# A change to a kernel

A Trainium2 kernel in raw Bass. Each change is traced through the code before it is run; then its result is given, and at the end why.

## The inputs

From the reference program:

~~~python
D_MODEL = 2048
BATCH = 1
SEQ = 128
DEPTH = 2
DEC_BATCH = 1
DEC_SEQ = 256
PAST_LEN = 128
GRID_W = 64
HEAD_DIM = 128
A_Q_HEADS = 8
A_KV_HEADS = 2
B_HEADS = 8
A_WIDTH = A_Q_HEADS * HEAD_DIM
A_KV_WIDTH = A_KV_HEADS * HEAD_DIM
B_WIDTH = B_HEADS * HEAD_DIM
L0_WIDTH = A_WIDTH + B_WIDTH
L0_IN = A_WIDTH + 2 * A_KV_WIDTH + 3 * B_WIDTH + L0_WIDTH
NA_WIN_H = 8
NA_WIN_W = 16
MLA_HEADS = 16
Q_LORA = 512
KV_LORA = 512
QK_NOPE = 128
QK_ROPE = 64
V_DIM = 128
L1_WIDTH = MLA_HEADS * V_DIM
L1_IN = Q_LORA + KV_LORA + QK_ROPE + L1_WIDTH
Q_BLOCK = 128
ROPE_THETA = 10000.0
EPS = 1e-6
NEG_INF = -1e30
kernel_name = 'hybrid_diffusion_prefix_step'
_drawn_inputs = setup_inputs
def setup_inputs(seed: int = 0) -> dict:
    key = jax.random.key(seed)
    ks = jax.random.split(key, 28)
    f32 = jnp.float32
    def nrm(k, shape, scale=1.0):
        return jax.random.normal(k, shape, f32) * scale
    def gain(k, n):
        return 1.0 + 0.05 * jax.random.normal(k, (n,), f32)
    D = D_MODEL
    return {
        'x_prompt': nrm(ks[0], (BATCH, SEQ, D)),
        'x_sample': nrm(ks[1], (DEC_BATCH, DEC_SEQ, D)),
        'cache_l0_a_k': nrm(ks[2], (DEC_BATCH, PAST_LEN, A_KV_HEADS, HEAD_DIM)),
        'cache_l0_a_v': nrm(ks[3], (DEC_BATCH, PAST_LEN, A_KV_HEADS, HEAD_DIM)),
        'cache_l0_b_k': nrm(ks[4], (DEC_BATCH, PAST_LEN, B_HEADS, HEAD_DIM)),
        'cache_l0_b_v': nrm(ks[5], (DEC_BATCH, PAST_LEN, B_HEADS, HEAD_DIM)),
        'cache_l1_ckv': nrm(ks[6], (DEC_BATCH, PAST_LEN, KV_LORA)),
        'cache_l1_krope': nrm(ks[7], (DEC_BATCH, PAST_LEN, QK_ROPE)),
        'c': nrm(ks[8], (DEC_BATCH, D)),
        'c_ctx': nrm(ks[9], (D,)),
        'l0_norm': gain(ks[10], D),
        'l0_ada_w': nrm(ks[11], (D, 3 * D), 0.5 * D ** -0.5),
        'l0_ada_b': nrm(ks[12], (3 * D,), 0.02),
        'l0_w_in': nrm(ks[13], (D, L0_IN), D ** -0.5),
        'l0_q_norm': gain(ks[14], HEAD_DIM),
        'l0_k_norm': gain(ks[15], HEAD_DIM),
        'l0_rpb': nrm(ks[16], (B_HEADS, 2 * NA_WIN_H - 1, 2 * NA_WIN_W - 1), 0.2),
        'l0_w_out': nrm(ks[17], (L0_WIDTH, D), L0_WIDTH ** -0.5),
        'l1_norm': gain(ks[18], D),
        'l1_ada_w': nrm(ks[19], (D, 3 * D), 0.5 * D ** -0.5),
        'l1_ada_b': nrm(ks[20], (3 * D,), 0.02),
        'l1_w_in': nrm(ks[21], (D, L1_IN), D ** -0.5),
        'l1_q_a_norm': gain(ks[22], Q_LORA),
        'l1_w_q_b': nrm(ks[23], (Q_LORA, MLA_HEADS * (QK_NOPE + QK_ROPE)), Q_LORA ** -0.5),
        'l1_kv_a_norm': gain(ks[24], KV_LORA),
        'l1_w_kv_b': nrm(ks[25], (KV_LORA, MLA_HEADS * (QK_NOPE + V_DIM)), KV_LORA ** -0.5),
        'l1_w_out': nrm(ks[26], (L1_WIDTH, D), L1_WIDTH ** -0.5),
        'final_norm': gain(ks[27], D),
    }
def setup_inputs(seed=0):
    import zlib
    import numpy as np
    out = dict(_drawn_inputs(seed))
    spreads = {}
    factors = {'cache_l0_a_k': 8.0,
     'cache_l0_a_v': 8.0,
     'cache_l0_b_k': 38.88,
     'cache_l0_b_v': 32.144,
     'cache_l1_ckv': 5.829,
     'cache_l1_krope': 8.0,
     'l0_q_norm': 8.0,
     'l0_rpb': 64.0,
     'l1_q_a_norm': 8.0,
     'l1_w_q_b': 2.676}
    for name, (base, spread) in spreads.items():
        noise = np.random.default_rng([zlib.crc32(name.encode()), seed]).standard_normal(out[name].shape)
        drawn = base * np.exp(spread * noise) if base else spread * noise
        out[name] = __import__('jax').numpy.asarray(drawn.astype(out[name].dtype))
    for name, factor in factors.items():
        out[name] = (out[name] * factor).astype(out[name].dtype)
    return out
~~~

## The kernel

This version passes the check below. Parts that the changes do not touch are left out, as marked.

~~~python
from contextlib import ExitStack
import numpy as np
import concourse.bass as bass
from concourse import mybir
F32 = mybir.dt.float32
F32R = mybir.dt.float32r
ALU = mybir.AluOpType
ACT = mybir.ActivationFunctionType
X = mybir.AxisListType.X
P = 128
D = 2048
KT = D // P
CH = 512
NT = 3
TOK = NT * P
KEYS = 4 * P
KEY_TILE = [0, 2, 3]
GRID_W = 64
WIN = 16
HEAD = 128
ROPE = 64
SLOT = 1024
# ... lines 23 to 28 stand in the diff
SC1 = (HEAD + ROPE) ** -0.5
GROUP = 4
UNITS = GROUP * NT
PAIR_SLOTS = 4
PAIR_EVAC = 6
PAIR_UNITS = 2 * NT
N_A, N_B, N_OUT, N_GATE, N_H = 2, 2, D // CH, D // CH, 4
W_KV = 0
W_QA = W_KV + SPC
W_A = W_QA + SPC
# ... lines 39 to 46 left out
M_KV = 0
M_QA = M_KV + NT
M_A = M_QA + NT
M_B = M_A + N_A * 2 * NT
# ... lines 51 to 53 left out
M_G = M_KR + 1
M_H = M_G + N_GATE * NT
M_O1 = M_H + N_H * 2 * PAIR_EVAC
M_END = M_O1 + N_OUT * NT
# ... lines 58 to 70 stand in the diff
X_QN = X_KROW + 1
X_CKV = X_QN + 4
X_KR = X_CKV + 4
X_U1 = X_KR + 1
# ... lines 75 to 77 left out
N_UB = N_UA + N_A * UNITS
N_UH = N_UB + N_B * UNITS
RES_0, ROWS_0 = 1, 1
# ... lines 81 to 83 left out
class At:
    def __init__(self, fixed, turn=None, per=0):
        self.fixed, self.turn, self.per = fixed, turn, per
    def plus(self, k):
        return At(self.fixed + k, self.turn, self.per)
    def count(self, off=0):
        c = self.fixed + off
        return c if self.turn is None else self.turn * self.per + c
    def ring(self, n):
        assert self.per % n == 0
        return self.fixed % n
    def lap(self, n):
        c = self.fixed // n
        return c if self.turn is None else self.turn * (self.per // n) + c
# ... lines 98 to 101 left out
def need(eng, sem, at, off=0):
    if at.turn is None:
        if at.fixed + off > 0:
            eng.wait_ge(sem, at.fixed + off)
    else:
        assert at.fixed + off > 0
        eng.wait_ge(sem, at.count(off))
def landed(eng, sems, at):
    n = len(sems)
    lap = at.lap(n)
    eng.wait_ge(sems[at.ring(n)], lap * 16 + 16)
# ... lines 113 to 119 left out
        self.before = Pair(index - 1, turn) if index > 0 else None
# ... lines 121 to 123 left out
class Chain:
    def __init__(self, eng, sem):
        self.eng, self.sem, self.at, self.k = eng, sem, At(0), 0
    def add(self, ins):
        ins.then_inc(self.sem, 1)
        self.k += 1
    def sync(self):
        self.eng.wait_ge(self.sem, self.at.count(self.k))
    def enter(self, turn, per):
        self.at, self.k = At(self.at.fixed + self.k, turn, per), 0
    def leave(self, turns):
        assert self.k == self.at.per, (self.k, self.at.per)
        self.at, self.k = At(self.at.fixed + turns * self.k), 0
# ... lines 137 to 140 left out
def build(nc, t_in, t_out):
    ctx = ExitStack()
    with ctx:
        top = [(nc.sbuf_base + 63) // 64 * 64]
        def sb(name, shape, dt=F32, at=None):
            size = int(np.prod(shape[1:])) * 4
            offset = top[0] if at is None else at
# ... lines 148 to 161 left out
        ada = sb("ada", [P, ADA_RING, SLOT])
# ... lines 163 to 174 left out
        v4 = sb("v4", [P, 4, CH])
        prob = sb("prob", [P, 3, 3 * P])
        probT = sb("probT", [P, 2, 3 * P])
        rows = sb("rows", [P, 6, CH])
# ... lines 179 to 193 left out
        vecT = sb("vecT", [P, 4, KT])
        half_tanh = sb("half_tanh", [P, 2, KT])
        silu_c = sb("silu_c", [P, KT, 32])
        mod = sb("mod", [P, 2, 2, KT])
# ... lines 198 to 202 left out
        stage = [st[:, 0], st[:, 1]]
# ... lines 204 to 207 left out
        G = [bank(f"gemm{i}") for i in range(3)]
        AD = bank("ada_bank")
        S = [bank("scores0"), bank("scores1")]
        TB = bank("turned")
        OB = bank("attended")
        BX = [S[0], S[1], TB, OB]
        PAIR_BANKS = G + [AD]
        raw_in = [sem(f"raw_in{i}") for i in range(RAW_RING)]
        ada_in = [sem(f"ada_in{i}") for i in range(ADA_RING)]
        hi_ready = sem("hi_ready")
        lo_ready = sem("lo_ready")
        w_used = sem("w_used")
        ada_used = sem("ada_used")
        rows_free = sem("rows_free")
        mm_done = sem("mm_done")
        evac = sem("evac")
        t_done = sem("t_done"); t_free = sem("t_free")
        x_done = sem("x_done"); x_free = sem("x_free")
# ... lines 226 to 230 left out
        ss_ready = sem("ss_ready"); ms_ready = sem("ms_ready"); rstd_ready = sem("rstd_ready")
# ... lines 232 to 235 left out
        const_in = sem("const_in"); vec_in = sem("vec_in"); rows_in = sem("rows_in")
        set_up = sem("set_up")
        kvn_ready = sem("kvn_ready"); qn_ready = sem("qn_ready"); group_copied = sem("group_copied")
# ... lines 239 to 243 left out
        res_done = sem("res_done"); x1_out = sem("x1_out"); y_ready = sem("y_ready")
# ... lines 245 to 259 left out
        def _(sp):
            def load_w(w):
                need(sp, lo_ready, w, 1 - RAW_RING)
                r = w.ring(RAW_RING)
                sp.dma_start(w_raw[:, r, :], t_in["w_all"][w.count()])\
                    .then_inc(raw_in[r], 16)
            def load_ada(a):
# ... lines 267 to 291 stand in the diff
                    for half in range(2):
                        load_ada(At(2 * HALVES + 2 * j + half, i, HALVES))
            for i in range(N_B):
                for j in range((4 if i < N_B - 1 else 3) * SPC):
                    load_w(At(W_B + i * 4 * SPC + j))
# ... lines 297 to 315 left out
        def _(pe):
            def product(out, pairs):
                last = None
                for n, ((ahi, alo), (bhi, blo)) in enumerate(pairs):
                    pe.matmul(out, alo, bhi, start=(n == 0), stop=False)
                    pe.matmul(out, ahi, blo, start=False, stop=False)
                    last = pe.matmul(out, ahi, bhi, start=False, stop=(n == len(pairs) - 1))
# ... lines 323 to 329 stand in the diff
                    pe.wait_ge(made[0], made[1] + KPS * (j + 1))
# ... lines 331 to 346 stand in the diff
            def ada_k(a, k, third):
                if k == 0:
                    need(pe, rows_free, third)
                for half in range(2):
                    at = a.plus(2 * k + half)
                    landed(pe, ada_in, at)
                    r = at.ring(ADA_RING)
                    for gg in range(2):
                        g = 2 * half + gg
                        last = pe.matmul(AD[32 * g:32 * g + 32, :], silu_c[:, k, :],
# ... lines 357 to 362 stand in the diff
                                        ident[0:height, 0:height])
                return last
            def turn_out(x, parts, width=P, height=P):
                need(pe, x_free, x, 1 - len(BX))
                turn(BX[x.ring(len(BX))], parts, width, height).then_inc(x_done, 1)
            def turn_in(tau, parts):
                need(pe, t_free, tau)
                turn(TB, parts).then_inc(t_done, 1)
# ... lines 371 to 383 left out
            def score(n, h, t, kh, latent=False):
# ... lines 385 to 388 left out
                last = pe.matmul(s[:, 0:width], qT[:, h, t * P:(t + 1) * P], kT[:, kh, keys],
                                 start=True, stop=not latent)
                if latent:
                    last = pe.matmul(s[:, 0:width], q_turned[:, h, t * P:(t + 1) * P],
                                     krT[:, keys], start=False, stop=True)
                last.then_inc(s_done, 1)
# ... lines 395 to 398 left out
            def attend(n, t, tau, values):
# ... lines 400 to 403 left out
                for b, kt in enumerate(tiles):
                    last = pe.matmul(out, probT[:, n.ring(2), b * P:(b + 1) * P], values(kt),
                                     start=(b == 0), stop=(b == len(tiles) - 1))
                last.then_inc(pv_done, 1)
            pe.wait_ge(vec_in, 80)
# ... lines 409 to 427 stand in the diff
                    if j == SPC - 1:
                        need(pe, t_free, tau, 2)
# ... lines 430 to 436 stand in the diff
                    if j >= 4:
                        h = j - 4
                        if h == 0:
                            need(pe, qn_ready, At(NT, i, NT))
# ... lines 441 to 443 left out
                for n in range(UNITS):
                    prob_turn(n0.plus(n), n % NT, tau.plus(1 + GROUP + n))
                    if n + 2 < UNITS:
                        if (n + 2) % NT == 0:
                            need(pe, t_free, tau, 2 + (n + 2) // NT)
                        score(n0.plus(n + 2), (n + 2) // NT, (n + 2) % NT, 0)
                    if n > 0:
# ... lines 451 to 457 stand in the diff
                tau, n0 = At(T_B + i * T_B_PER), At(N_UB + i * UNITS)
                for j in range(3 * SPC):
                    if j == 3 * SPC - 1:
                        need(pe, t_free, tau, 2 * GROUP)
                        score(n0, 0, 0, 0)
# ... lines 463 to 469 stand in the diff
                        turn_in(tau.plus(h), token_blocks(stage[0], h * P))
                    if SPC + 1 <= j < SPC + 5:
                        h = j - SPC - 1
                        need(pe, evac, m, NT)
# ... lines 474 to 481 left out
                for n in range(UNITS):
# ... lines 483 to 486 left out
                        attend_b(n - 1)
                    for j in beside(n) if i < N_B - 1 else []:
                        chunk_slot(At(w0 + 3 * SPC + j), j, m.plus(3 * NT))
                attend_b(UNITS - 1)
# ... lines 491 to 497 stand in the diff
                for j in range(SPC):
                    chunk_slot(At(W_O0 + SPC + j, i, SPC), j, At(M_O0 + NT, i, NT))
            turned_chunk(X_X1, W_QL, M_QL, (hlo, KT), xn_ready)
# ... lines 501 to 504 left out
            whi = w_hi[:, w.ring(SPLIT_RING), :].rearrange("p (k n) -> p k n", k=KT)
            wlo = w_lo[:, w.ring(SPLIT_RING), :].rearrange("p (k n) -> p k n", k=KT)
            product(AD[0:ROPE, 0:TOK], [((whi[:, k], wlo[:, k]), (act_hi[:, k, :], act_lo[:, k, :]))
                                        for k in range(KT)]).then_inc(w_used, 1)
            pe.wait_ge(evac, M_KR + 1)
# ... lines 510 to 513 left out
            pe.wait_ge(qn_ready, N_A * NT + NT)
            pe.wait_ge(kvn_ready, 2)
# ... lines 516 to 525 left out
            pe.wait_ge(x_free, X_U1)
            def pair_product(g, c):
                w, s_ = g.w.plus(c // 2), c // 2
# ... lines 529 to 532 left out
                if c < NT and g.before is None:
                    pe.wait_ge(evac, M_H - NT + 1 + c)
# ... lines 535 to 540 left out
                bank_ = PAIR_BANKS[c % 4]
                if c < 4:
                    cols = slice((c % 2) * P, (c % 2 + 1) * P)
                    last = product(bank_[:, 0:TOK], [((hi_[:, k, cols], lo_[:, k, cols]),
                                                      (qn_hi[:, k], qn_lo[:, k])) for k in range(4)])
                elif c < 6:
                    cols = slice((c - 4) * P, (c - 3) * P)
                    last = product(bank_[:], [((hi_[:, k, cols], lo_[:, k, cols]),
                                               (ckv_hi[:, k], ckv_lo[:, k])) for k in range(4)])
                else:
                    for n in range(2):
                        kt = 2 * (c - 6) + n
                        rows_t = slice(kt * P, (kt + 1) * P)
                        last = product(bank_[:, 2 * P * n:2 * P * (n + 1)],
# ... lines 555 to 597 left out
            pe.wait_ge(t_free, T_H + N_H * T_H_PER)
# ... lines 599 to 603 left out
        def _(act):
            copy = lambda out, in_, scale=1.0: act.activation(out, in_, ACT.Copy, scale=scale)
            def split_hi(w, width=SLOT):
                landed(act, raw_in, w)
                need(act, w_used, w, 1 - SPLIT_RING)
                copy(w_hi[:, w.ring(SPLIT_RING), 0:width], w_raw[:, w.ring(RAW_RING), 0:width])\
                    .then_inc(hi_ready, 1)
            def act_high(k, base):
                if base == 0:
                    act.wait_ge(h_ready, k + 1)
                else:
                    act.wait_ge(x_free, X_X1 + k + 1)
                copy(act_hi[:, k, :], act_f[:, k, :]).then_inc(hhi, 1)
            def turned_high(x, out, width):
                need(act, x_done, x, 1)
                copy(out, BX[x.ring(len(BX))][:, 0:width]).then_inc(xhi, 1)
            def tile_done(m, w, t):
                if t < NT - 1:
# ... lines 622 to 631 stand in the diff
                    copy(u[:, t, at_(col, CH)], G[t][:], 0.5)
                    act.activation(stage[1][:, t, :], G[t][:], ACT.Tanh, scale=0.5).then_inc(evac, 1)
            def exponent(n, t):
                width = P if t == 0 else 3 * P
# ... lines 636 to 638 left out
                act.activation(prob[:, n.ring(3), 0:width], S[n.ring(2)][:, 0:width], ACT.Exp,
                               bias=nmax[:, n.ring(4):n.ring(4) + 1],
                               accum_out=rsum[:, n.ring(4):n.ring(4) + 1]).then_inc(p_ready, 1)
            def square_sums(rows_, sizes, at, width, before):
                for t, tile in enumerate(sizes):
                    if before + t > 0:
                        act.wait_ge(ss_ready, before + t)
                    act.activation(stage_flat[:, 0:width], rows_[:, tile, 0:width], ACT.Square,
                                   accum_out=ss[:, at + t:at + t + 1]).then_inc(ss_ready, 1)
            act.dma_start(u[:, 0, :], t_in["x_prompt"][0]).then_inc(x_in[0], 16)
# ... lines 649 to 651 left out
            act.wait_ge(x_free, X_VEC + 1)
            act.activation(half_tanh[:], vecT[:, 0:2, :], ACT.Tanh, scale=0.5).then_inc(tanh_ready, 1)
            for t in range(NT):
                act.wait_ge(x_in[t], 16)
# ... lines 656 to 677 stand in the diff
                    w = At(W_A + j, i, 2 * SPC)
# ... lines 679 to 689 stand in the diff
                        copy(k_group, v4[:, :, bass.ds(i * HEAD, HEAD)]).then_inc(group_copied, 1)
                        copy(v_group, v4[:, :, bass.ds(i * HEAD + 2 * HEAD, HEAD)])\
                            .then_inc(group_copied, 1)
                    if j == SPC - 1:
# ... lines 694 to 708 left out
            for i in range(N_B):
                m, tau = At(M_B + i * 4 * NT), At(T_B + i * T_B_PER)
# ... lines 711 to 808 left out
            def pair_out(g, c):
# ... lines 810 to 813 left out
                bank_, h = PAIR_BANKS[c % 4], 2 * g.parity
# ... lines 815 to 843 left out
        def _(dve):
            own = Chain(dve, v_own)
            def split_lo(w, width=SLOT):
                need(dve, hi_ready, w, 1)
                r = w.ring(SPLIT_RING)
                dve.tensor_tensor(w_lo[:, r, 0:width], w_raw[:, w.ring(RAW_RING), 0:width],
                                  w_hi[:, r, 0:width].bitcast(F32), ALU.subtract).then_inc(lo_ready, 1)
            def modulate(k, base):
                for v, cols in ((0, slice(0, P)), (1, slice(P, TOK))):
                    last = dve.tensor_scalar(act_f[:, k, cols], act_f[:, k, cols], mod[:, 1, v, k:k + 1],
                                             mod[:, 0, v, k:k + 1], ALU.mult, ALU.add)
                last.then_inc(h_ready, 1)
            def modulate_turned(k):
                dve.wait_ge(x_done, X_X1 + k + 1)
                for v, cols in ((0, slice(0, P)), (1, slice(P, TOK))):
                    last = dve.tensor_scalar(act_f[:, k, cols], BX[(X_X1 + k) % 4][:, cols],
                                             mod[:, 1, v, k:k + 1], mod[:, 0, v, k:k + 1],
                                             ALU.mult, ALU.add)
                last.then_inc(x_free, 1)
            def act_low(k, base):
                dve.wait_ge(hhi, base + k + 1)
                dve.tensor_tensor(act_lo[:, k, :], act_f[:, k, :], act_hi[:, k, :].bitcast(F32),
                                  ALU.subtract).then_inc(hlo, 1)
            def tokens_turned(first):
                for k in range(KT):
                    dve.wait_ge(x_done, first + k + 1)
                    dve.tensor_copy(act_f[:, k, :], BX[(first + k) % 4][:, 0:TOK]).then_inc(x_free, 1)
            def modulation(first, third, gain):
                for which in range(2):
                    x = first + which
                    dve.wait_ge(x_done, x + 1)
                    for v in range(2):
                        part = BX[x % 4][:].rearrange("p (j g q) -> p q g j", j=4, g=4)[:, v]
                        out = mod[:, which, v, :].rearrange("p (g j) -> p g j", g=4)
                        if which == 0:
                            ins = dve.tensor_copy(out, part)
                        else:
                            ins = dve.scalar_tensor_tensor(
                                out=out, in0=part, scalar=1.0,
                                in1=vecT[:, gain, :].rearrange("p (g j) -> p g j", g=4),
                                op0=ALU.add, op1=ALU.mult)
                        if v == 0:
                            own.add(ins)
# ... lines 887 to 892 stand in the diff
                    if third_at.turn is not None else rows[:, third_at.fixed, :]
                dve.tensor_tensor(rows_at, AD[:], rows_at, ALU.add).then_inc(rows_free, 1)
            powers = [0, None, 0]
            def root(turn, base, width, inverse, at=0):
                own.sync()
                dve.tensor_scalar(ms[:, 0:width], ss[:, at:at + width], inverse, EPS, ALU.mult, ALU.add)\
                    .then_inc(ms_ready, 1)
                need(dve, rstd_ready, At(base + 1, turn, 1) if turn is not None else At(base + 1))
            def normalise_tokens(power):
                dve.wait_ge(ss_ready, SS_AT[power])
# ... lines 903 to 912 left out
            def rotate(x, heads, width, cos, sin, done=None):
# ... lines 914 to 924 left out
                last = dve.tensor_tensor(x, x, swapped[:, 0:heads * width].rearrange("p (h d) -> p h d", h=heads),
# ... lines 926 to 962 left out
            def finish_gate(m, gates, col):
                for t in range(NT):
                    need(dve, evac, m.plus(t), 1)
                    at = u[:, t, at_(col, CH)]
                    dve.scalar_tensor_tensor(out=at, in0=stage[1][:, t, :], scalar=1.0, in1=at,
                                             op0=ALU.add, op1=ALU.mult).then_inc(gate_done, 1)
                need(dve, gate_done, gates, NT)
            def turned_low(x, hi, out, width, high_at):
                dve.wait_ge(xhi, high_at + 1)
                dve.tensor_tensor(out, BX[x % 4][:, 0:width], hi.bitcast(F32), ALU.subtract)\
                    .then_inc(x_free, 1)
# ... lines 974 to 980 left out
            def key_norms():
                dve.wait_ge(ss_ready, 2 * NT)
                dve.wait_ge(const_in, CONSTS * 16)
                own.add(dve.tensor_scalar(gain_q[:], gain_q[:], SC0, None, ALU.mult))
                for t in range(NT):
                    own.add(dve.reduce_sum(ss[:, 2 * t:2 * t + 2],
                                           stage[1][:, t, 0:2 * HEAD].rearrange("p (h d) -> p h d", h=2), X))
                root(None, 1, 2 * NT, 1.0 / HEAD)
                for t in range(NT):
                    x = v4[:, KEY_TILE[t], 0:2 * HEAD].rearrange("p (h d) -> p h d", h=2)
                    head_norm(x, 2, 2 * t, gain_k)
                    if t > 0:
                        rotate(x, 2, HEAD, cos0[:, t - 1, :], sin0[:, t - 1, :])
                dve.memset(ms[:, 15:16], 1.0).then_inc(kvn_ready, 1)
            def residual(i, col):
# ... lines 996 to 999 left out
                for t in range(NT):
                    dve.tensor_tensor(u[:, t, at_(col, CH)], stage[0][:, t, :], stage[1][:, t, :],
                                      ALU.add).then_inc(res_done, 1)
            dve.memset(silu_c[:], 0.0).then_inc(set_up, 1)
            dve.memset(mhalf[:], -0.5).then_inc(set_up, 1)
# ... lines 1005 to 1011 stand in the diff
                    columns += 1
            dve.wait_ge(set_up, 3)
            dve.wait_ge(x_done, X_VEC + 1)
            dve.tensor_copy(vecT[:].rearrange("p a k -> p (a k)"), BX[X_VEC % 4][:, 0:4 * KT])\
                .then_inc(x_free, 1)
# ... lines 1017 to 1020 left out
            dve.tensor_scalar(silu_c[:, :, 0:2].rearrange("p k v -> p v k"), half_tanh[:], 0.5, None,
                              ALU.mult).then_inc(silu_ready, 1)
            normalise_tokens(0)
# ... lines 1024 to 1051 stand in the diff
                for j in range(SPC):
                    if j == 1:
                        need(dve, ss_ready, At(3 * NT, i, NT))
                        own.add(dve.reduce_sum(ss[:, 0:NT * GROUP],
# ... lines 1056 to 1091 left out
            for i in range(N_B):
                m, tau = At(M_B + i * 4 * NT), At(T_B + i * T_B_PER)
# ... lines 1094 to 1133 left out
            for c in range(N_OUT):
                for t in range(NT):
                    part = u[:, t, c * CH:(c + 1) * CH]
# ... lines 1137 to 1226 left out
            dve.wait_ge(evac, M_O1 + NT)
# ... lines 1228 to 1244 left out
            for t in range(NT):
                dve.scalar_tensor_tensor(out=u[:, t, :], in0=u[:, t, :], scalar=rstd[:, t:t + 1],
                                         in1=fnorm[:], op0=ALU.mult, op1=ALU.mult).then_inc(y_ready, 1)
        @block.gpsimd
        def _(pool):
            def power(at):
                need(pool, ms_ready, at, 1)
                pool.tensor_tensor(rstd[:], ms[:], mhalf[:], ALU.pow).then_inc(rstd_ready, 1)
            def to_all(out, vector, sem_):
                pool.dma_start(out, spread_rows(vector)).then_inc(sem_, 16)
            def spread_rows(vector):
                return bass.AP(vector.tensor, vector.offset, [[0, P]] + [list(d) for d in vector.ap])
            for name, tile in (("cos0", cos0), ("sin0", sin0), ("cos1", cos1), ("sin1", sin1),
                               ("mask", mask)):
# ... lines 1259 to 1270 stand in the diff
                .then_inc(cache_in, 16)
            pool.wait_ge(set_up, 3)
            power(At(0))
            rpb = t_in["l0_rpb"]
# ... lines 1275 to 1296 stand in the diff
            kb = t_out["b_k"][0].rearrange("t h d -> t (h d)")
            vb = t_out["b_v"][0].rearrange("t h d -> t (h d)")
            pool.wait_ge(side_out, 32)
            for i in range(N_B):
# ... lines 1301 to 1304 left out
                pool.dma_start(kcache[:], kc[:, bass.ds(i * CH, CH)]).then_inc(kc_in, 16)
                pool.dma_start(v4[:, 1, :], vc[:, bass.ds(i * CH, CH)]).then_inc(vc_in, 16)
                pool.dma_start(bias[:].rearrange("p h q r c -> p (h q) (r c)"),
                               bias_dram.rearrange("h (q p) n -> p (h q) n", p=P)
                               [:, bass.ds(i * 2 * GROUP, 2 * GROUP), :]).then_inc(bias_in, 16)
# ... lines 1310 to 1312 left out
                    .then_inc(bias_ready, 1)
                need(pool, evac, m, NT)
                pool.dma_start(kb[:, bass.ds(i * CH, CH)], stage[1][:, 0, :]).then_inc(kb_out, 16)
                need(pool, evac, m, 2 * NT)
# ... lines 1317 to 1323 stand in the diff
                pool.wait_ge(grow_out, 32 * (layer + 1))
                for v in range(2):
                    to_all(gate_bc[:, v, :], gate_dram[layer, v], gbc_in)
            pool.wait_ge(o_done, N_UH)
# ... lines 1328 to 1330 left out
            pool.dma_start(rope_q[:], t_in["rope_q"]).then_inc(gain_in, 16)
            for i in range(N_OUT):
                need(pool, res_done, At(RES_0 + i * NT))
                cols = bass.ds(i * CH, CH)
                pool.dma_start(stage[1][:, 0, :], t_in["x_prompt"][0][:, cols]).then_inc(res_in, 16)
# ... lines 1336 to 1341 left out
            pool.wait_ge(vb_out, N_B * 16)
            pool.dma_start(v4[:, 1, :], t_in["cache_l1_ckv"][0]).then_inc(lc_in, 16)
            pool.dma_start(krows[:, 1, 0, :], t_in["cache_l1_krope"][0]).then_inc(lc_in, 16)
            power(At(3 + N_A))
            pool.wait_ge(kvn_ready, 2)
            pool.dma_start(t_out["ckv"][0], v4[:, 0, :]).then_inc(side_out, 16)
# ... lines 1348 to 1350 left out
            for i in range(N_OUT):
                need(pool, res_done, At(RES_0 + (N_OUT + i) * NT))
                pool.dma_start(stage[1], x1_dram[:, :, bass.ds(i * CH, CH)]).then_inc(res_in, 16)
# ... lines 1354 to 1362 left out
            pool.wait_ge(kb_out, N_B * 16)
            pool.wait_ge(vb_out, N_B * 16)
# ... lines 1365 to 1370 left out
def slots(w, columns):
    out = []
    for c in columns:
        part = w[:, c:c + CH].reshape(KT // KPS, KPS, P, CH)
        out.append(part.transpose(0, 2, 1, 3).reshape(KT // KPS, P, SLOT))
    return out
def lay_out(x):
# ... lines 1378 to 1394 left out
    q = np.concatenate([q, q[..., HEAD + partner]], -1).transpose(2, 1, 0, 3)
    kv = f["l1_w_kv_b"].reshape(4, P, 8, 2, 2, HEAD).transpose(2, 4, 1, 0, 3, 5)
    heads = np.concatenate([q.reshape(8, 2, P, SLOT), kv.reshape(8, 2, P, SLOT)], 1)
    parts.append(heads.reshape(8 * PAIR_SLOTS, P, SLOT))
# ... lines 1399 to 1406 stand in the diff
    for n, width in ((0, HEAD), (1, ROPE)):
        a = width // 2
        inv = (1.0 / (np.float32(10000.0) ** (np.arange(a // 2, dtype=np.float32) * np.float32(2.0) / np.float32(a)))).astype(np.float32)
        angles = [(np.float32(1) * pos.astype(np.float32))[:, None] * inv for pos in (token // GRID_W, token % GRID_W)]
# ... lines 1411 to 1430 left out
def kernel(**inputs):
# ... lines 1432 to 1434 left out
    arrays = lay_out(inputs)
    t_in = {n: nc.dram_tensor(f"in_{n}", a.shape, F32, kind="ExternalInput").ap()
# ... lines 1437 to 1441 left out
~~~

## The check

Each version is built for the chip and then run in the instruction-level simulator with its race detector on. The run must end, and the outputs must be finite and agree with the reference within bounds. A version can fail by a data race, a semaphore race, a deadlock, NaN or inf, wrong values, a read of memory that it has not written, or a refusal by the build. The simulator fills memory that was never written with NaN and refuses most reads of bytes that still belong to an earlier tile.

## Change 1, to the kernel above

~~~diff
--- before.py
+++ after.py
@@ -23,6 +23,7 @@
 SPC = KT * CH // SLOT
 KPS = SLOT // CH
 RAW_RING, SPLIT_RING, ADA_RING = 4, 2, 8
+QUARTERS, KPQ = D // CH, CH // P
 HALVES = 2 * KT
 EPS = 1e-6
 SC0 = HEAD ** -0.5
@@ -58,13 +59,13 @@
 T_A_PER = 1 + GROUP + UNITS
 T_B_PER = 2 * GROUP + UNITS
 T_H_PER = UNITS
-T_A = 1
+T_M = 1
+T_A = T_M + QUARTERS
 T_B = T_A + N_A * T_A_PER
 T_H = T_B + N_B * T_B_PER
 X_VEC = 0
 X_X0 = X_VEC + 1
-X_MOD0 = X_X0 + KT
-X_U0 = X_MOD0 + 2
+X_U0 = X_X0 + KT
 X_MOD1 = X_U0 + KT
 X_X1 = X_MOD1 + 2
 X_KROW = X_X1 + KT
@@ -267,25 +268,23 @@
                 need(sp, ada_used, a, 1 - ADA_RING)
                 r = a.ring(ADA_RING)
                 sp.dma_start(ada[:, r, :], t_in["ada_all"][a.count()]).then_inc(ada_in[r], 16)
-            first = 2 * HALVES - 2 * ADA_RING
             for n, name in enumerate(("c_ctx", "c", "l0_norm", "l1_norm")):
                 src = t_in[name]
                 src = src[0] if name == "c" else src
                 sp.dma_start(vec[KT * n:KT * n + KT, :], src.rearrange("(k p) -> k p", p=P))\
                     .then_inc(vec_in, 16)
             sp.dma_start(ident[:], t_in["ident"]).then_inc(vec_in, 16)
-            for j in range(ADA_RING):
+            for j in range(KT - 4):
                 load_ada(At(j))
-            with sp.Fori(0, first // ADA_RING - 1) as i:
-                for j in range(ADA_RING):
-                    load_ada(At(ADA_RING + j, i, ADA_RING))
             for j in range(RAW_RING):
                 load_w(At(W_KV + j))
-            with sp.Fori(0, 2) as i:
-                for j in range(ADA_RING):
-                    load_ada(At(first + j, i, ADA_RING))
-            for j in range(RAW_RING, 2 * SPC):
-                load_w(At(W_KV + j))
+            for j in range(KT - 4, KT):
+                load_ada(At(j))
+            with sp.Fori(0, QUARTERS - 1) as i:
+                for j in range(RAW_RING):
+                    for k in range(4):
+                        load_ada(At(KT + 4 * j + k, i, KT))
+                    load_w(At(W_KV + RAW_RING + j, i, RAW_RING))
             with sp.Fori(0, N_A) as i:
                 for j in range(2 * SPC):
                     load_w(At(W_A + j, i, 2 * SPC))
@@ -323,7 +322,7 @@
                 return last
             def split_pair(hi, lo, *index):
                 return hi[index], lo[index]
-            def chunk_slot(w, j, m, made=None):
+            def chunk_slot(w, j, m, made=None, banks=None):
                 r = w.ring(SPLIT_RING)
                 need(pe, lo_ready, w, 1)
                 if made is not None:
@@ -331,16 +330,17 @@
                 whi = w_hi[:, r, :].rearrange("p (k n) -> p k n", k=KPS)
                 wlo = w_lo[:, r, :].rearrange("p (k n) -> p k n", k=KPS)
                 for t in range(NT):
-                    if j == 0:
+                    if j == 0 and banks is None:
                         need(pe, evac, m.plus(t), 1 - NT)
+                    bank_ = (banks or G)[t]
                     rows_t = slice(t * P, (t + 1) * P)
                     for kk in range(KPS):
                         k = KPS * j + kk
                         first, end = (k == 0), (k == KT - 1)
                         ahi, alo = act_hi[:, k, rows_t], act_lo[:, k, rows_t]
-                        pe.matmul(G[t][:], alo, whi[:, kk], start=first, stop=False)
-                        pe.matmul(G[t][:], ahi, wlo[:, kk], start=False, stop=False)
-                        last = pe.matmul(G[t][:], ahi, whi[:, kk], start=False, stop=end)
+                        pe.matmul(bank_[:], alo, whi[:, kk], start=first, stop=False)
+                        pe.matmul(bank_[:], ahi, wlo[:, kk], start=False, stop=False)
+                        last = pe.matmul(bank_[:], ahi, whi[:, kk], start=False, stop=end)
                     if j == SPC - 1 and t < NT - 1:
                         last.then_inc(mm_done, 1)
                 last.then_inc(w_used, 1)
@@ -357,6 +357,16 @@
                                          ada[:, r, gg * CH:(gg + 1) * CH],
                                          start=(k == 0), stop=(k == KT - 1), tile_position=(0, 32 * g))
                     last.then_inc(ada_used, 1)
+            def ada_quarter(q, k):
+                if k == 0:
+                    pe.wait_ge(rows_free, ROWS_0 + q)
+                at = At(KT * q + k)
+                landed(pe, ada_in, at)
+                for g in range(4):
+                    last = pe.matmul(AD[32 * g:32 * g + 32, 0:CH // 2], silu_c[:, k, :],
+                                     ada[:, at.ring(ADA_RING), g * CH // 2:(g + 1) * CH // 2],
+                                     start=(k == 0), stop=(k == KT - 1), tile_position=(0, 32 * g))
+                last.then_inc(ada_used, 1)
             def turn(bank_, parts, width=P, height=P):
                 for n, part in enumerate(parts):
                     last = pe.transpose(bank_[0:width, n * height:(n + 1) * height], part,
@@ -409,19 +419,20 @@
             turn_out(At(X_VEC), [vec[0:4 * KT, :]], P, 4 * KT)
             pe.wait_ge(silu_ready, 1)
             for k in range(KT):
-                ada_k(At(0), k, At(ROWS_0))
+                ada_quarter(0, k)
             pe.wait_ge(xn_ready, NT)
             for k in range(KT):
                 turn_out(At(X_X0 + k), token_blocks(u, k * P))
-            for k in range(KT):
-                ada_k(At(HALVES), k, At(ROWS_0 + 1))
-            pe.wait_ge(rows_free, ROWS_0 + 2)
-            for which in range(2):
-                turn_out(At(X_MOD0 + which), [rows[:, which, j * P:(j + 1) * P] for j in range(4)])
-            for j in range(SPC):
-                chunk_slot(At(W_KV + j), j, At(M_KV), (hlo, 0))
-            for j in range(SPC):
-                chunk_slot(At(W_QA + j), j, At(M_QA))
+            for q in range(QUARTERS):
+                pe.wait_ge(rows_free, ROWS_0 + q + 1)
+                turn_in(At(T_M + q), [rows[:, q // 2, (q % 2) * CH // 2 + j * P:(q % 2) * CH // 2 + (j + 1) * P]
+                                      for j in range(2)])
+                for s_ in range(4):
+                    if q + 1 < QUARTERS:
+                        for k in range(4):
+                            ada_quarter(q + 1, 4 * s_ + k)
+                    c, j = s_ // 2, 2 * q + s_ % 2
+                    chunk_slot(At(W_KV + 4 * q + s_), j, At((M_KV, M_QA)[c]), (hlo, 0), (G, [S[0], S[1], OB])[c])
             with pe.Fori(0, N_A) as i:
                 m, tau, n0 = At(M_A, i, 2 * NT), At(T_A, i, T_A_PER), At(N_UA, i, UNITS)
                 for j in range(SPC):
@@ -430,7 +441,7 @@
                         score(n0, 0, 0, 0)
                         score(n0.plus(1), 0, 1, 0)
                     chunk_slot(At(W_A + j, i, 2 * SPC), j, m)
-                    ada_k(At(2 * HALVES, i, HALVES), j, At(ROWS_0 + 2, i, 1))
+                    ada_k(At(2 * HALVES, i, HALVES), j, At(ROWS_0 + QUARTERS, i, 1))
                     if j == 2:
                         need(pe, group_copied, At(2, i, 2))
                         turn_in(tau, [k_group[:, kt, :] for kt in range(4)])
@@ -451,7 +462,7 @@
                         attend_a(n - 1)
                     for j in beside(n):
                         chunk_slot(At(W_A + SPC + j, i, 2 * SPC), j, m.plus(NT))
-                        ada_k(At(2 * HALVES, i, HALVES), SPC + j, At(ROWS_0 + 2, i, 1))
+                        ada_k(At(2 * HALVES, i, HALVES), SPC + j, At(ROWS_0 + QUARTERS, i, 1))
                 attend_a(UNITS - 1)
             for i in range(N_B):
                 w0, m = W_B + i * 4 * SPC, At(M_B + i * 4 * NT)
@@ -463,7 +474,7 @@
                         score(n0.plus(1), 0, 1, 0)
                     chunk_slot(At(w0 + j), j % SPC, m.plus(NT * (j // SPC)))
                     for k in ada_beside(j):
-                        ada_k(At((2 + N_A + i) * HALVES), k, At(ROWS_0 + 2 + N_A + i))
+                        ada_k(At((2 + N_A + i) * HALVES), k, At(ROWS_0 + QUARTERS + N_A + i))
                     if 1 <= j < 5:
                         h = j - 1
                         need(pe, evac, m)
@@ -491,7 +502,7 @@
             pe.wait_ge(o_done, N_UH)
             pe.wait_ge(t_free, T_H)
             turned_chunk(X_U0, W_O0, M_O0, (x_free, X_U0))
-            pe.wait_ge(rows_free, ROWS_0 + 6)
+            pe.wait_ge(rows_free, ROWS_0 + QUARTERS + 4)
             for which in range(2):
                 turn_out(At(X_MOD1 + which), [rows[:, 3 + which, j * P:(j + 1) * P] for j in range(4)])
             with pe.Fori(0, N_OUT - 1) as i:
@@ -622,10 +633,10 @@
                     need(act, mm_done, finished(m), t + 1)
                 else:
                     need(act, w_used, w, 1)
-            def evacuate(m, w, outs, scale=1.0):
+            def evacuate(m, w, outs, scale=1.0, banks=G):
                 for t, out in enumerate(outs):
                     tile_done(m, w, t)
-                    copy(out, G[t][:], scale).then_inc(evac, 1)
+                    copy(out, banks[t][:], scale).then_inc(evac, 1)
             def evacuate_gate(m, w, col, tiles=range(NT)):
                 for t in tiles:
                     tile_done(m, w, t)
@@ -656,22 +667,21 @@
                 square_sums(u, [t], t, D, t)
             split_hi(At(0))
             split_hi(At(1))
-            act_high(0, 0)
-            act_high(1, 0)
-            for j in range(SPC):
-                for k in range(2 * j + 2, min(2 * j + 4, KT)):
+            for q in range(QUARTERS):
+                for k in range(KPQ * q, KPQ * (q + 1)):
                     act_high(k, 0)
-                if j == SPC - 1:
-                    evacuate(At(M_KV), At(W_KV + j), [v4[:, kt, :] for kt in KEY_TILE])
-                split_hi(At(W_KV + j + 2))
-            act.wait_ge(evac, NT)
-            for t in range(NT):
-                act.activation(stage[1][:, t, 0:2 * HEAD], v4[:, KEY_TILE[t], 0:2 * HEAD], ACT.Square)\
-                    .then_inc(ss_ready, 1)
-            for j in range(SPC):
-                if j == SPC - 1:
-                    evacuate(At(M_QA), At(W_QA + j), [stage[0][:, t, :] for t in range(NT)])
-                split_hi(At(W_QA + j + 2))
+                for w in range(4 * q, 4 * q + 4):
+                    if w == 2 * SPC - 3:
+                        evacuate(At(M_KV), At(w), [v4[:, kt, :] for kt in KEY_TILE])
+                    if w == 2 * SPC - 2:
+                        act.wait_ge(evac, NT)
+                        for t in range(NT):
+                            act.activation(stage[1][:, t, 0:2 * HEAD], v4[:, KEY_TILE[t], 0:2 * HEAD],
+                                           ACT.Square).then_inc(ss_ready, 1)
+                    if w == 2 * SPC - 1:
+                        evacuate(At(M_QA), At(w), [stage[0][:, t, :] for t in range(NT)],
+                                 banks=[S[0], S[1], OB])
+                    split_hi(At(w + 2))
             with act.Fori(0, N_A) as i:
                 m, tau, n0 = At(M_A, i, 2 * NT), At(T_A, i, T_A_PER), At(N_UA, i, UNITS)
                 for j in range(SPC):
@@ -679,11 +689,12 @@
                     if j == 0:
                         need(act, evac, m)
                         need(act, o_done, n0)
-                        act.wait_ge(kvn_ready, 1)
+                        act.wait_ge(ms_ready, 2)
                         for t in range(NT):
                             act.activation(stage[1][:, t, :], stage[0][:, t, :], ACT.Square)\
                                 .then_inc(ss_ready, 1)
                     if j == 1:
+                        act.wait_ge(kvn_ready, 1)
                         act.wait_ge(cache_in, 32)
                         need(act, t_done, tau)
                         need(act, pv_done, n0)
@@ -887,6 +898,31 @@
                     ins.then_inc(x_free, 1)
                 dve.wait_ge(x_free, first + 2)
                 own.sync()
+            def modulation_quarter(q):
+                tau = At(T_M + q)
+                need(dve, t_done, tau, 1)
+                for which in range(2):
+                    for v in range(2):
+                        part = TB[:, 0:CH // 2].rearrange("p (j g q) -> p q g j", j=2, g=4)\
+                            [:, v, 2 * which:2 * which + 2]
+                        out = mod[:, which, v, KPQ * q:KPQ * (q + 1)].rearrange("p (g j) -> p g j", g=2)
+                        if which == 0:
+                            own.add(dve.tensor_copy(out, part))
+                        else:
+                            ins = dve.scalar_tensor_tensor(
+                                out=out, in0=part, scalar=1.0,
+                                in1=vecT[:, 2, KPQ * q:KPQ * (q + 1)].rearrange("p (g j) -> p g j", g=2),
+                                op0=ALU.add, op1=ALU.mult)
+                            if v == 0:
+                                own.add(ins)
+                            else:
+                                ins.then_inc(t_free, 1)
+                need(dve, t_free, tau, 1)
+                own.sync()
+            def add_quarter(q):
+                dve.wait_ge(ada_used, KT * (q + 1))
+                at = rows[:, q // 2, (q % 2) * CH // 2:(q % 2 + 1) * CH // 2]
+                dve.tensor_tensor(at, AD[:, 0:CH // 2], at, ALU.add).then_inc(rows_free, 1)
             def add_rows(third_at):
                 need(dve, ada_used, At(HALVES * (third_at.fixed + 1), third_at.turn, HALVES * third_at.per))
                 rows_at = rows[:, bass.ds(third_at.count(), 1), :].rearrange("p o n -> p (o n)") \
@@ -1005,7 +1041,7 @@
             dve.memset(ms[:], 1.0).then_inc(set_up, 1)
             columns = 0
             for first, counts in ((N_UA, (s_done, mx_ready, p_ready, pv_done, o_done)),
-                                  (T_A, (t_done, t_free)), (RES_0, (res_done,)),
+                                  (T_M, (t_done, t_free)), (RES_0, (res_done,)),
                                   (ROWS_0, (rows_free,))):
                 for count in counts:
                     dve.memset(begun[:, columns:columns + 1], 0.0).then_inc(count, first)
@@ -1024,28 +1060,24 @@
             for t in range(NT):
                 dve.tensor_scalar(u[:, t, :], u[:, t, :], rstd[:, t:t + 1], None, ALU.mult)\
                     .then_inc(xn_ready, 1)
-            dve.wait_ge(rows_in, 8 * 16)
-            add_rows(At(0))
+            dve.wait_ge(rows_in, 12 * 16)
+            add_quarter(0)
             tokens_turned(X_X0)
-            add_rows(At(1))
             split_lo(At(0))
             split_lo(At(1))
-            dve.wait_ge(x_free, X_MOD0)
-            modulation(X_MOD0, 0, 2)
-            for k in range(2):
-                modulate(k, 0)
-            for k in range(2):
-                act_low(k, 0)
-            for j in range(SPC):
-                for k in range(2 * j + 2, min(2 * j + 4, KT)):
+            dve.wait_ge(x_free, X_X0 + KT)
+            for q in range(QUARTERS):
+                modulation_quarter(q)
+                for k in range(KPQ * q, KPQ * (q + 1), 2):
                     modulate(k, 0)
-                for k in range(2 * j + 2, min(2 * j + 4, KT)):
+                    modulate(k + 1, 0)
                     act_low(k, 0)
-                split_lo(At(W_KV + j + 2))
-            for j in range(SPC):
-                split_lo(At(W_QA + j + 2))
-                if j == 2:
-                    key_norms()
+                    act_low(k + 1, 0)
+                for w in range(4 * q, 4 * q + 4):
+                    if w % 4 == 3 and q + 1 < QUARTERS:
+                        add_quarter(q + 1)
+                    split_lo(At(w + 2))
+            key_norms()
             with dve.Fori(0, N_A) as i:
                 m, tau, n0 = At(M_A, i, 2 * NT), At(T_A, i, T_A_PER), At(N_UA, i, UNITS)
                 own.enter(i, OWN_A)
@@ -1259,12 +1291,17 @@
                 pool.dma_start(tile[:], t_in[name]).then_inc(const_in, 16)
             for name, tile in (("l0_q_norm", gain_q), ("l0_k_norm", gain_k)):
                 to_all(tile[:], t_in[name], const_in)
-            for layer in range(2):
-                b = t_in[f"l{layer}_ada_b"]
-                for g in range(4):
-                    src = bass.AP(b.tensor, b.offset + g * CH, [[0, 32], [D, 3], [1, CH]])
-                    pool.dma_start(rows[32 * g:32 * g + 32, 3 * layer:3 * layer + 3, :], src)\
-                        .then_inc(rows_in, 16)
+            b0, b1 = t_in["l0_ada_b"], t_in["l1_ada_b"]
+            for g in range(4):
+                group = slice(32 * g, 32 * g + 32)
+                quarters = bass.AP(b0.tensor, b0.offset + (g // 2) * D + (g % 2) * CH // 2,
+                                   [[0, 32], [CH, QUARTERS], [1, CH // 2]])
+                pool.dma_start(rows[group, 0:2, :].rearrange("p a (b n) -> p (a b) n", b=2), quarters)\
+                    .then_inc(rows_in, 16)
+                pool.dma_start(rows[group, 2, :], bass.AP(b0.tensor, b0.offset + 2 * D + g * CH,
+                                                          [[0, 32], [1, CH]])).then_inc(rows_in, 16)
+                pool.dma_start(rows[group, 3:6, :], bass.AP(b1.tensor, b1.offset + g * CH,
+                                                            [[0, 32], [D, 3], [1, CH]])).then_inc(rows_in, 16)
             pool.dma_start(v4[:, 1, 0:2 * HEAD], t_in["cache_l0_a_k"][0].rearrange("t h d -> t (h d)"))\
                 .then_inc(cache_in, 16)
             pool.dma_start(v4[:, 1, 2 * HEAD:4 * HEAD], t_in["cache_l0_a_v"][0].rearrange("t h d -> t (h d)"))\
@@ -1275,22 +1312,21 @@
             table = (2 * 8 - 1) * (2 * WIN - 1)
             def bias_tables(heads):
                 for h in heads:
-                    pool.wait_ge(w_used, W_KV + 2 * h + 1)
+                    pool.wait_ge(w_used, W_A + 2 + 2 * h)
                     for qr in range(4):
                         base = h * table + (7 - qr) * (2 * WIN - 1) + WIN - 1
                         src = bass.AP(rpb.tensor, base, [[2 * WIN - 1, 4], [-1, GRID_W], [1, GRID_W]])
                         pool.dma_start(bias_dram[h, GRID_W * qr:GRID_W * (qr + 1), :]
                                        .rearrange("q (r c) -> r q c", r=4), src).then_inc(table_out, 16)
-            bias_tables(range(4))
             power(At(1))
-            bias_tables(range(4, N_B * GROUP))
             pool.wait_ge(kvn_ready, 1)
             pool.dma_start(t_out["a_k"][0].rearrange("t h d -> t (h d)"), v4[:, 0, 0:2 * HEAD])\
                 .then_inc(side_out, 16)
             pool.dma_start(t_out["a_v"][0].rearrange("t h d -> t (h d)"), v4[:, 0, 2 * HEAD:4 * HEAD])\
                 .then_inc(side_out, 16)
-            with pool.Fori(0, N_A) as i:
-                power(At(2, i, 1))
+            power(At(2))
+            bias_tables(range(N_B * GROUP))
+            power(At(3))
             pool.wait_ge(table_out, 16 * 4 * N_B * GROUP)
             kc = t_in["cache_l0_b_k"][0].rearrange("t h d -> t (h d)")
             vc = t_in["cache_l0_b_v"][0].rearrange("t h d -> t (h d)")
@@ -1317,7 +1353,7 @@
                 pool.dma_start(vb[:, bass.ds(i * CH, CH)], v4[:, 0, :]).then_inc(vb_out, 16)
             def gate_rows(layer, third, after):
                 pool.wait_ge(*after)
-                pool.wait_ge(rows_free, ROWS_0 + 6)
+                pool.wait_ge(rows_free, ROWS_0 + QUARTERS + 4)
                 for v in range(2):
                     pool.dma_start(gate_dram[layer, v].rearrange("(g n) -> g n", g=4),
                                    rows[v:v + 97:32, third, :]).then_inc(grow_out, 16)
@@ -1399,8 +1435,12 @@
     parts += slots(f["l1_w_out"], range(0, D, CH))
     arrays = {"w_all": np.concatenate(parts)}
     assert len(arrays["w_all"]) == W_END
+    first = arrays["w_all"][:2 * SPC].reshape(2, SPC // 2, 2, P, SLOT)
+    arrays["w_all"][:2 * SPC] = first.transpose(1, 0, 2, 3, 4).reshape(2 * SPC, P, SLOT)
     arrays["ada_all"] = np.stack([f["l0_ada_w"], f["l1_ada_w"]]).reshape(2, KT, P, 3, 2, SLOT)\
         .transpose(0, 3, 1, 4, 2, 5).reshape(6 * HALVES, P, SLOT)
+    arrays["ada_all"][:2 * HALVES] = f["l0_ada_w"][:, :2 * D].reshape(KT, P, 2, QUARTERS, CH)\
+        .transpose(3, 0, 1, 2, 4).reshape(2 * HALVES, P, SLOT)
     for name in NAMES:
         arrays[name] = f[name]
     token = np.arange(2 * P)
~~~

### Trace

1. The diff, in order.
- Constants: `QUARTERS, KPQ` are 4 and 4. `T_M = 1` and `T_A = 5` reserve four new TB turns. `X_MOD0` goes, so `X_U0` moves from 19 to 17.
- SP: 12 ada slots, 4 weight slots, 4 ada slots, then three trips of 16 ada and 4 weight slots.
- `chunk_slot`: optional banks, with the `evac` wait skipped when banks are given.
- `ada_quarter`: AD columns 0 to 255, `ada_used`, `rows_free`.
- PE prologue: quarters of the modulation through `turn_in` into TB, and chunks into G and into S0, S1, OB.
- `rows_free` offsets become `ROWS_0 + QUARTERS`.
- ACT: `evacuate` takes banks; one interleaved prologue loop; the `kvn_ready` wait moves to j == 1 and `ms_ready` 2 takes its place.
- DVE: `modulation_quarter`, `add_quarter`, `begun` with `T_M`, a reordered prologue.
- Pool: twelve row loads instead of eight; later bias tables; explicit `power` calls.
- Host: the first 16 weight slots and the first 64 ada slots are permuted.

2. Do the SP loads cover every slot? Ada: 12 + 4 + 3·16 = 64 = 2·HALVES. Weights: 4 + 3·4 = 16 = 2·SPC. Ada 8 waits for `ada_used` 1, which PE raises in `ada_quarter(0, 0)`; ada 11 waits for 4. Weights 0 to 3 need no `lo_ready`. The consumers' indices `KT * q + k` and `W_KV + 4 * q + s_` run through the same ranges. Nothing stalls the prefix.

3. Host order. Slot 4q + s_ must hold chunk c = s_ // 2, part j = 2q + s_ % 2. The reshape `(2, SPC // 2, 2, ...)` has axes chunk, q, part, and the transpose puts q first, giving index 4q + 2c + part. This matches. The ada reshape to (KT, P, 2, 4, 512) and transpose (3, 0, 1, 2, 4) gives slot 16q + k with 512 shift columns and then 512 scale columns. PE group g takes 256 of them, so g 0 and 1 are shift and g 2 and 3 are scale. The bias offset `(g // 2) * D + (g % 2) * CH // 2` with step CH per quarter agrees.

4. Modulation indices. The turned TB holds two blocks j of 128 columns; in each, column 32g + v is group g, row v. The feature is 512q + 256(g % 2) + 128j + partition, so k in the quarter is 2(g % 2) + j. DVE's output view `(g j)` with g=2 and the input slice `2 * which:2 * which + 2` give the same index. The values match.

5. Progress through the chunks. At q = 0, DVE issues `modulation_quarter(0)`, four `modulate`/`act_low` pairs, and `split_lo(2)`, `(3)`, `(4)`; it then waits in `add_quarter(1)` for `ada_used` 32. PE reaches those last four ada steps at s_ = 3, before chunk slot 3, and chunk slots 0 to 2 need `lo_ready` 3 at most. `split_hi(4)` needs `w_used` 3, which chunk 2 supplies. At q = 3 no further `add_quarter` exists, and ACT evacuates KV at w = 13, whose slot is s_ = 1, j = 7. QA ends at w = 15. No cycle shows.

6. TB has two users in the prologue: `BX = [S[0], S[1], TB, OB]` and `turn(TB, parts)`. Is the first `turn_in` ordered after DVE's last read of TB as a BX bank? Tokens use x = 1 to 16. The TB entries are x % 4 == 2, so 2, 6, 10 and 14.

DVE's reader is `dve.tensor_copy(act_f[:, k, :], BX[(first + k) % 4][:, 0:TOK]).then_inc(x_free, 1)`. The vector transpose X_VEC gives `x_free` its first increment, so the copy of x = 14 brings `x_free` to 15.

PE's waits: `need(pe, x_free, x, 1 - len(BX))` gives `x_free` >= x − 3. For x = 14 it is 11, for x = 15 it is 12, and for x = 16, the last, it is 13. At 13 only x <= 12 has been copied; x = 13 and x = 14 may be pending.

7. Following PE past x = 16: `pe.wait_ge(rows_free, ROWS_0 + q + 1)` is `rows_free` >= 2 at q = 0. Who raises it to 2? `begun` supplies 1, and `add_quarter(0)` supplies the next. DVE's order is `add_quarter(0)` and then `tokens_turned(X_X0)`, so the increment precedes every token copy and says nothing about them.

Then `turn_in(At(T_M + 0), ...)` has `need(pe, t_free, tau)`, that is `t_free` >= 1, which the `begun` memset satisfies. `turn` itself contains only `pe.transpose` calls. No wait on `x_free` stands between the x = 16 transpose and this write.

8. A run by hand: `x_free` reaches 13 when DVE finishes x = 12. PE issues three transposes of x = 16 into S0, then two transposes into TB columns 0 to 255. DVE at that time starts the copy of x = 13 from S1 and then x = 14 from TB columns 0 to 383. The TB read and the TB write overlap or swap, with no semaphore path between them. The PSUM page of the Trainium skill says a TensorE write beside a VectorE read in one bank and quadrant raises a collision, and that guarding must be by bank. All 128 partitions are involved.

The deleted code had `turn_out(At(X_MOD0 + which), ...)`, whose `need` on `x_free` covered the reuse of its banks; that wait went with the block. DVE's `dve.wait_ge(x_free, X_X0 + KT)` comes before its own modulation and does not hold PE back.

9. Is the reuse of the other BX banks ordered? S0, S1 and OB are first written by chunk slot 2, after the first `chunk_slot` waited for `hlo`. DVE reaches `act_low` only after `x_free` 17, so those banks are clear. Later turns, q = 1 to 3, wait `t_free` 2 to 4, raised by `modulation_quarter`. Only the first TB turn is exposed.

10. Remaining places, briefly. `ada_quarter(q + 1, 0)` overwrites AD after `rows_free` q + 2, raised by the matching add. The 32-column tile positions match the output partitions. `rows_in` 192 matches twelve loads. The `T_A` and `ROWS_0 + QUARTERS` offsets agree with the counts of four turns and four adds.

11. The unordered write of TB by the first `turn_in`, against DVE's copy of x = 14, is present on every schedule as a missing order, and is met before any output. If the read lost, `act_f` would be wrong as well, but the detector should report the access first. Forecast: a data race on the TB bank.

Verdict before the run: it fails with a data race (chance of passing: 4 in 100).

### Result

The version failed with a data race.

~~~text
PsumBankConflict: PSUM bank conflict (core 0): PE WRITE(turned) and the earlier DVE READ(turned) both use PSUM bank 6, partitions 0-31, and nothing orders them: the earlier instruction is DVE instruction #34 and engine PE is only synchronized with DVE instructions through #32.
Prior Instruction I-8789 : DVE TensorCopy wait:S[x_done]>=15 out=[dt.float32@act_f_51_set+4992:[[6144, 128], [1, 384]]] in=[dt.float32@turned_set:[[512, 128], [1, 384]]]  update:S[x_free]++1
Current Instruction I-1480 :  PE Matmult wait:S[t_free]>=1 out=[dt.float32@turned_set:[[512, 128], [1, 128]]] in=[dt.float32@ident_82_set:[[128, 128], [1, 128]], dt.float32@rows_70_set:[[3072, 128], [1, 128]]] start_tensor_calc=True stop_tensor_calc=True is_transpose=True tile_size=(128, 128) tile_position=(0, 0) 
~~~

## Trying a fix

Steps 6 to 8 already found this fault. DVE instruction #34 is the TB copy of x = 14 (`x_done` >= 15), while PE is synchronized only through #32, the copy of x = 12; its first `turn_in` waits only for `t_free` >= 1.

~~~diff
--- before.py
+++ after.py
@@ -424,4 +424,5 @@
             for k in range(KT):
                 turn_out(At(X_X0 + k), token_blocks(u, k * P))
+            pe.wait_ge(x_free, X_X0 + KT)
             for q in range(QUARTERS):
                 pe.wait_ge(rows_free, ROWS_0 + q + 1)
~~~

`x_free` reaches 17 only after DVE's last token copy, so the TB copy of x = 14 precedes the first turn. All sixteen transposes are issued before the wait, and `add_quarter(0)` needs only quarter 0, so no cycle arises. The same wait clears S0, S1 and OB for the chunks. Later turns have `t_free`. The remaining risk is a second fault in left-out lines that depend on the shifted X numbers or reordered prologue. Chance of passing: 85 in 100.

The patched version passed the check.

The pass confirms that the missing order was this one and the check found no second fault behind it; the patched version was not run on a chip. The added wait cures the fault: 15 would cover TB's reader, and 17 also gives up a possible overlap with the last two token copies. The forecast's "`add_quarter(0)` needs only quarter 0" is too narrow: `dve.wait_ge(rows_in, 12 * 16)` stands before it.

## Why change 1 failed

The Trainium skill's PSUM page gives the deciding rule: accesses by two engines to one bank and quadrant must be ordered. It reports an error notification and wrong data for colliding reads, so a run on the chip could go wrong too (not tried there).

Before the change two waits protected TB. The one that step 8 names reached 15 at the second modulation transpose, which used TB itself. Ahead of it, `pe.wait_ge(rows_free, ROWS_0 + 2)` waited for `add_rows(At(1))`, which followed `tokens_turned`.

The trace in hindsight. Steps 6 to 8 decided it: they named the right bank, the x = 14 copy, the bound of 13 and the two waits that say nothing of that copy. Step 8 gave one of the two protections that the old code had; the `rows_free` count was the other. Its "guarding must be by bank" is stricter than the page, which asks for order per bank and quadrant; with all 128 partitions in use the verdict is the same.

Step 9's view that the other BX banks and the later TB turns are ordered fits the patched version, which adds only the one wait, though for the banks that wait now gives the order as well. The pass also supports steps 2 to 5 and 10 on progress, layout and counts in the simulator.

To carry over. When a bank that rotates in one ring gains a second use under another semaphore, compute what the ring's last wait covers (here a count of 16 − 4 + 1 = 13, so the copies up to x = 12), and check that some wait before the new write covers the bank's last reader. When an increment such as `rows_free` moves ahead of a loop, recheck what its waiters used to learn from it.
